# A change to a kernel

A Trainium2 kernel in raw Bass. Each change is traced through the code before it is run; then its result is given, and at the end why.

## The inputs

From the reference program:

~~~python
D_MODEL = 1024
BATCH = 1
SEQ = 1024
DEPTH = 2
DEC_BATCH = 8
DEC_SEQ = 1
PAST_LEN = 2048
PAGE_SIZE = 128
N_MEM = 256
MEM_HEADS = 4
MEM_HD = D_MODEL // MEM_HEADS
FOX_HEADS = 8
FOX_HD = 64
FOX_WIDTH = FOX_HEADS * FOX_HD
Q_BLOCK = 128
POOL_WINDOWS = (2, 4, 8, 16)
POOL_GROUPS = len(POOL_WINDOWS)
POOL_WIDTH = D_MODEL // 2
POOL_GC = POOL_WIDTH // POOL_GROUPS
POOL_BUF = max(POOL_WINDOWS) - 1
SSM_HEADS = 16
SSM_HD = 64
SSM_INNER = SSM_HEADS * SSM_HD
SSM_GROUPS = 2
SSM_STATE = 128
CONV_W = 4
SSM_CHUNK = 128
CONV_CH = SSM_INNER + 2 * SSM_GROUPS * SSM_STATE
GMLP_WIDTH = D_MODEL // 2
GMLP_GROUPS = 4
GMLP_GC = GMLP_WIDTH // GMLP_GROUPS
GMLP_CHUNK = 128
D_FF = -(-8 * D_MODEL // (3 * 256)) * 256
ALPHA = (2 * DEPTH) ** 0.25
BETA = (8 * DEPTH) ** -0.25
LN_EPS = 1e-5
N_AB = (DEPTH + 1) // 2
N_CD = DEPTH // 2
AB_IN = 3 * FOX_WIDTH + FOX_HEADS + POOL_WIDTH
AB_OUT = FOX_WIDTH + POOL_WIDTH
CD_IN = SSM_INNER + CONV_CH + SSM_HEADS + 2 * GMLP_WIDTH
~~~

The reference program's inputs, by name, type and shape:

~~~text
x_prompt: float32 [1, 1024, 1024]
x_sample: float32 [8, 1, 1024]
cache_fox_k: float32 [1, 160, 128, 8, 64]
cache_fox_v: float32 [1, 160, 128, 8, 64]
cache_fox_logf: float32 [1, 160, 128, 8]
state_pool: float32 [1, 8, 15, 512]
state_conv: float32 [1, 8, 3, 1536]
state_ssm: float32 [1, 8, 16, 64, 128]
cache_mem_k: float32 [2, 8, 256, 4, 256]
cache_mem_v: float32 [2, 8, 256, 4, 256]
page_table: int32 [8, 16]
mem_prompt: float32 [1, 256, 1024]
w_in_ab: float32 [1, 1024, 2056]
b_forget: float32 [1, 8]
w_pool: float32 [1, 4, 128, 128]
pool_scale: float32 [1, 512]
w_out_ab: float32 [1, 1024, 1024]
w_in_cd: float32 [1, 1024, 3600]
conv_w: float32 [1, 4, 1536]
conv_b: float32 [1, 1536]
dt_bias: float32 [1, 16]
a_log: float32 [1, 16]
d_skip: float32 [1, 16]
ssm_norm_w: float32 [1, 1024]
gmlp_ln_g: float32 [1, 512]
gmlp_ln_b: float32 [1, 512]
w_spatial: float32 [1, 4, 128, 128]
b_spatial: float32 [1, 4, 128]
w_out_cd: float32 [1, 1536, 1024]
ln_mix_g: float32 [2, 1024]
ln_mix_b: float32 [2, 1024]
w_xq: float32 [2, 1024, 1024]
w_xk: float32 [2, 1024, 1024]
w_xv: float32 [2, 1024, 1024]
w_xo: float32 [2, 1024, 1024]
ln_x_g: float32 [2, 1024]
ln_x_b: float32 [2, 1024]
w_gate: float32 [2, 1024, 2816]
w_up: float32 [2, 1024, 2816]
w_down: float32 [2, 2816, 1024]
ln_ff_g: float32 [2, 1024]
ln_ff_b: float32 [2, 1024]
~~~

## The kernel

This version passes the check below. Parts that the changes do not touch are left out, as marked.

~~~python
from contextlib import ExitStack
import concourse.bass as bass
from concourse import mybir
F32 = mybir.dt.float32
F32R = mybir.dt.float32r
I32 = mybir.dt.int32
ALU = mybir.AluOpType
ACT = mybir.ActivationFunctionType
AX = mybir.AxisListType
RMAX = bass.bass_isa.ReduceOp.max
RADD = bass.bass_isa.ReduceOp.add
ds = bass.ds
P = 128
D = 1024
DC = D // P
SEQ = 1024
NT = SEQ // P
DECB = 8
TOK = SEQ + DECB
# ... lines 20 to 22 left out
ALPHA = (2 * DEPTH) ** 0.25
LN_EPS = 1e-5
BIG = 1e30
FH, FD = 8, 64
FW = FH * FD
PAGE, NPG = 128, 16
# ... lines 29 to 31 left out
NMEM, MH, MD = 256, 4, 256
SH, SD, SN, SG = 16, 64, 128, 2
SI = SH * SD
# ... lines 35 to 40 left out
def hybrid_step(nc, A, O):
    with ExitStack() as ctx:
        sems = {}
        def sem(name):
            if name not in sems:
                sems[name] = ctx.enter_context(nc.semaphore(name))
            return sems[name]
        def sb(name, shape, dt=F32, at=None):
            return (at or ctx).enter_context(nc.sbuf_tensor(name, shape, dt))
# ... lines 50 to 60 left out
        raw_w = sb("raw_w", [P, 2, DC, P])
        under_w = ExitStack()
        beside_halves = sb("beside_halves", [P, 2, DC, P], F32, under_w)
        head_too = sb("head_too", [P, 2, SEQ], F32, under_w)
# ... lines 65 to 93 left out
        dskip = sb("dskip", [P, DC])
# ... lines 95 to 98 left out
        xs_area = ExitStack()
        xs = sb("xs", [P, 2, DC, TOK], F32R, xs_area)
        rest = ExitStack()
# ... lines 102 to 111 left out
        rest = ExitStack()
# ... lines 113 to 115 left out
        rest = ExitStack()
        v_by_sums = sb("v_by_sums", [P, 2, D], F32, rest)
        rest.close()
        rest = ExitStack()
# ... lines 120 to 140 left out
        xs_area = ExitStack()
# ... lines 142 to 152 left out
        vpage = sb("vpage", [P, 4, 2, FW], F32, xs_area)
        s_own = sb("s_own", [P, 2, FW], F32, xs_area)
        dlt_s = sb("dlt_s", [P, 4, DECB], F32, xs_area)
        xs_area.close()
        xs_area = ExitStack()
        mkv = sb("mkv", [P, 4, 2, D], F32, xs_area)
        qbx = sb("qbx", [P, 2, D], F32, xs_area)
        probx = sb("probx", [P, 2, D], F32, xs_area)
        pTx = sb("pTx", [P, 2, 2 * MH, P], F32, xs_area)
        qn_area = ExitStack()
        qn = sb("qn", [DECB, D], F32, qn_area)
        qn_area.close()
        smz = sb("smz", [P, DECB, 2, MH, DECB], F32, xs_area)
        xs_area.close()
        rest = ExitStack()
        sb("beside_xs", [P, 2, DC, TOK], F32R, rest)
        xbc = sb("xbc", [P, 12, TOK], F32, rest)
        acc = sb("acc", [P, 2, TOK], F32, rest)
# ... lines 171 to 177 stand in the diff
        dec_chunk = sb("dec_chunk", [P, SH, NT], F32, rest)
        ys = sb("ys", [P, DC, DECB], F32, rest)
        rest.close()
        rest = ExitStack()
        sb("beside_xs_too", [P, 2, DC, TOK], F32R, rest)
        sb("under_yd", [P, DC, TOK], F32, rest)
        yd_lo = sb("yd_lo", [P, 4, TOK], F32R, rest)
        rest.close()
        b_nat = work[:, 0:2].rearrange("p a (i n) -> p (a i) n", n=2 * SN)
        cbT = work[:, 2:4].rearrange("p g (i n) -> p g i n", n=P)
        xs_area = ExitStack()
        xdt = sb("xdt", [P, NT, SI], F32, xs_area)
# ... lines 190 to 195 stand in the diff
        xs_area = ExitStack()
        gv = sb("gv", [P, 4, TOK], F32, xs_area)
        gu = sb("gu", [P, 4, TOK], F32, xs_area)
        sst = sb("sst", [P, DECB, DC, SN], F32, xs_area)
        xs_area.close()
        xs_area = ExitStack()
        yd_hi = sb("yd_hi", [P, 4, TOK], F32R, xs_area)
        xs_area.close()
        ps = ctx.enter_context(nc.psum_tensor("ps", [P, 8, 512], F32))
# ... lines 205 to 208 left out
        STEPS = {
            "pe": ("colsT_ready", "gate_logits0", "gate_logits1", "gate_logits2", "gate_turned", "qT_ready", "lfT_ready", "gate_sums",
                    "gate_rowsT", "stateT_ready", "ulastT_ready", "s_natT_ready", "u_mapped0", "u_mapped1", "u_mapped2", "u_mapped3", "own_spread", "s_values_ready",
                    "convT_turned", "dt_logits0", "dt_logits1", "dt_logits2", "dt_turned", "dt_sums",
                    "dt_rowsT", "tailT_ready", "s_bcT_ready", "lastT_ready", "wmT_turned", "v_rowT"),
# ... lines 214 to 222 left out
        pe_steps, act_steps, dve_steps, pool_steps = (sem(f"{e}_steps") for e in ("pe", "act", "dve", "pool"))
        marked = {e: 0 for e in STEPS}
        def step(name):
            return next(names.index(name) + 1 for names in STEPS.values() if name in names)
        def mark(name):
            e = next(e for e, names in STEPS.items() if name in names)
            marked[e] += 1
            assert marked[e] == step(name), (name, marked[e])
            return 1
        w_loaded = [sem("w_loaded0"), sem("w_loaded1")]
        hi_ready, lo_ready, tile_done = sem("hi_ready"), sem("lo_ready"), sem("tile_done")
# ... lines 234 to 243 left out
        def load_tile(sp, s, g, src):
            sp.wait_ge(hi_ready, 2 * g - 1 + s)
            sp.wait_ge(lo_ready, 2 * g - 1 + s)
            sp.dma_start(raw_w[:, s], src).then_inc(w_loaded[s], 16)
        def load_pair(sp, g, src0, src1, nk=DC, first=False):
            for s, src in enumerate((src0, src1)):
                if not first:
                    sp.wait_ge(hi_ready, 2 * g - 1 + s)
                    sp.wait_ge(lo_ready, 2 * g - 1 + s)
                sp.dma_start(raw_w[:, s, 0:nk, :], src).then_inc(w_loaded[s], 16)
        def split_hi(act, s, g, first=False):
            act.wait_ge(w_loaded[s], 16 * (g + 1))
            if not first:
                act.wait_ge(tile_done, 2 * g - 1 + s)
            act.copy(spl_w[:, s, 0], raw_w[:, s]).then_inc(hi_ready, 1)
        def split_lo(dve, s, g):
            dve.wait_ge(hi_ready, 2 * g + s + 1)
            dve.tensor_tensor(spl_w[:, s, 1], raw_w[:, s], spl_w[:, s, 0].bitcast(F32),
                              ALU.subtract).then_inc(lo_ready, 1)
        def product_tile(pe, s, g, act_in, nk=DC, n=NB, width=TB, first=False, split=None):
            pe.wait_ge(lo_ready, 2 * g + s + 1)
# ... lines 265 to 275 left out
            mm.then_inc(tile_done, 1)
        def product_pair(pe, g, act_in, split):
            for s in range(2):
                pe.wait_ge(lo_ready, 2 * g + s + 1)
                pe.wait_ge(set_free[s], g)
            for k in range(DC):
                pe.wait_ge(split[0], split[1] + k + 1)
                for s in range(2):
# ... lines 284 to 287 left out
                    if k == DC - 1:
                        mm.then_inc(tile_done, 1)
# ... lines 290 to 297 left out
        G0, G1, at = {}, {}, 0
# ... lines 299 to 303 left out
        COL = {"ln_mix_g": 0, "ln_mix_b": 16, "ln_x_g": 32, "ln_x_b": 48, "ln_ff_g": 64,
# ... lines 305 to 313 left out
        def chain(eng, name):
            s, n = sem(name + "_chain"), chains.setdefault(name, [0])
            def then(ins):
                n[0] += 1
                ins.then_inc(s, 1)
                eng.wait_ge(s, n[0])
            return then
# ... lines 321 to 420 left out
        def sp_stream(sp, name, src, nk=DC, skip=0):
# ... lines 422 to 551 left out
        def act_ab_in(act):
            def evac_to(c0, scale):
                def evac(s, i, g):
                    act.activation(blocks(chunk(proj, c0 + 2 * i + s)), ps_set[s], ACT.Copy,
                                   scale=scale).then_inc(set_free[s], 1)
# ... lines 557 to 655 left out
        def dve_gate_sums(dve):
# ... lines 657 to 659 left out
            within, total = ps[:, 6, 0:n].rearrange("p (n h) -> p h n", h=FH), gate(2, FH)
# ... lines 661 to 782 left out
        def act_pool(act):
# ... lines 784 to 787 left out
            for g in range(4):
# ... lines 789 to 791 left out
                act.activation(proj[:, 12 + g, 0:SEQ], y_ps[g % 2], ACT.Copy,
                               scale=col("pool_scale", g)).then_inc(sem("pool_copied"), 1)
            act.wait_ge(sem("pool_products"), 5)
            for g in range(4):
                ins = act.activation(proj[:, 12 + g, SEQ:TOK], ps[:, 0, DECB * g:DECB * (g + 1)], ACT.Copy,
                                     scale=col("pool_scale", g))
# ... lines 798 to 896 left out
        page_loaded = [sem(f"page_loaded{slot}") for slot in range(4)]
        pages_used = sem("pages_used")
        N_STEP = DECB * NPG // 2
# ... lines 900 to 955 left out
        def dve_sample_softmax(dve):
# ... lines 957 to 959 left out
            past = sc[:, :, :, 0:NPG]
# ... lines 961 to 1020 left out
        def dve_sample_out(dve):
            dve.wait_ge(pe_steps, step("s_values_ready"))
            p_new = ps[:, 7, 128:192].rearrange("p (b c r) -> p r c b", b=DECB, r=2)
            for r in range(2):
                rs = slice(FD * r, FD * (r + 1))
                ins = dve.tensor_tensor(s_new[rs], proj[rs, 8:12, SEQ:TOK], p_new[rs, r], ALU.mult)
# ... lines 1027 to 1154 left out
        def dve_residual(alpha, ln=None, scaled=None):
            def evac(s, i, g):
# ... lines 1157 to 1159 left out
                if scaled:
                    scaled(dve.tensor_tensor(blocks(gated[s]), ps_set[s], blocks(rstd), ALU.mult))
                    ins = dve.tensor_tensor(chunk(x, 2 * i + s), chunk(x, 2 * i + s), gated[s], ALU.add)
                elif alpha:
                    ins = dve.scalar_tensor_tensor(out=xm, in0=xm, scalar=ALPHA, in1=ps_set[s], op0=ALU.mult, op1=ALU.add)
                else:
                    ins = dve.tensor_tensor(xm, xm, ps_set[s], ALU.add)
# ... lines 1167 to 1221 left out
        def act_norm_stats(act, ln):
# ... lines 1223 to 1227 left out
            for t in range(NB):
                act.wait_ge(sem("ln_dve_step"), n + t + 1)
                ins = act.activation(third(sum_sq, t), third(sum_sq, t), ACT.Ln, bias=eps[:, 0:1])
# ... lines 1231 to 1264 left out
        LN_G, LN_B = [], []
# ... lines 1266 to 1465 left out
        def act_cross(act, L):
# ... lines 1467 to 1472 left out
            for i in range(NT + 2):
                if i < NT:
# ... lines 1475 to 1478 left out
                    for h in range(MH):
                        m = MH * (i % 2) + h
                        act.activation(probx[:, i % 2, NMEM * h:NMEM * (h + 1)],
                                       ps[:, 2 * (i % 2) + h // 2, NMEM * (h % 2):NMEM * (h % 2 + 1)], ACT.Exp,
                                       bias=nmax[:, m:m + 1], accum_out=rsum[:, m:m + 1]).then_inc(sem("x_exp"), 1)
# ... lines 1484 to 1499 left out
        def dve_cross(dve, L, hi0):
            N0 = NT * L
            then = chain(dve, "dve")
            def keys(b):
                dve.wait_ge(sem(f"mkv_loaded{b % 4}"), 16 * (3 * L + b // 4 + 1))
                dve.wait_ge(sem(f"q_row_loaded{b % 2}"), 16 * (DECB // 2 * (L + 1) + b // 2 + 1))
                for a in range(2):
                    for h in range(MH):
                        kv = mkv[:, b % 4, a, MD * h:MD * (h + 1)]
                        ins = dve.tensor_tensor_reduce(kv, kv, qbx[:, b % 2, MD * h:MD * (h + 1)], 1.0, 0.0,
# ... lines 1510 to 1544 left out
            for b in range(DECB):
                ins = dve.tensor_tensor(smz[:, b, :, :, b], smx[:, b], smr[:, 3, b].unsqueeze(1).to_broadcast([P, 2, MH]), ALU.mult)
# ... lines 1547 to 1628 left out
        LAST = 3 * DEPTH - 1
# ... lines 1630 to 1638 left out
        def act_last_norm(act):
            act_norm_stats(act, LAST)
            for k in range(DC):
                act.wait_ge(sem("ln_shifted"), DC * LAST + k + 1)
                act.activation(x[:, k], x[:, k], ACT.Identity, bias=cols[:, LN_B[LAST] + k:LN_B[LAST] + k + 1],
                               scale=cols[:, LN_G[LAST] + k:LN_G[LAST] + k + 1]).then_inc(sem("ln_x"), 1)
# ... lines 1645 to 1669 left out
        acs_d = scratch("acs_d", [SH, SEQ])
# ... lines 1671 to 1710 left out
        def act_cd_in(act):
            def spill(name):
                c0, m0, func = SPILL[name]
                def evac(s, i, g):
# ... lines 1715 to 1718 left out
                    act.activation(blocks(acc[:, s]), ps_set[s], func).then_inc(set_free[s], 1)
                    act.wait_ge(set_free[s], g + 1)
                    act.dma_start(spill_d[ds(c0 + 2 * i + s, 1)].rearrange("a p n -> (a p) n"), acc[:, s]).then_inc(spilled[s], 16)
# ... lines 1722 to 1724 left out
            act.copy(convT[:], ps[:, 7, 0:288].rearrange("p (c b j) -> p c b j", c=12, b=DECB)).then_inc(act_steps, mark("convT_ready"))
# ... lines 1726 to 1731 left out
            def conv_out(c, s):
                settle(act, 5 - s)
                act.wait_ge(sem("conv_sum"), c + 1)
                act.activation(chunk(xbc, c), acc[:, s], ACT.Silu).then_inc(sem("conv_done"), 1)
            g0 = G0["cd_xbc"]
            def body(i, first=False):
                for s in range(2):
                    g, c = g0 + i, 2 * i + s
                    split_hi(act, 1 - s, g + s)
                    act.wait_ge(tile_done, 2 * g + s + 1)
                    settle(act, s)
                    act.activation(blocks(chunk(xbc, c)), ps_set[s], ACT.Copy).then_inc(sem("raw_ready"), 1)
# ... lines 1744 to 1748 left out
                    act.activation(blocks(acc[:, s]), ps_set[s], ACT.Identity,
                                   bias=cols[:, ds(COL["conv_b"] + c, 1)],
                                   scale=cols[:, ds(COL["conv_w"] + 36 + c, 1)]).then_inc(set_free[s], 1)
# ... lines 1752 to 1757 left out
        def dve_cd_in(dve):
# ... lines 1759 to 1764 left out
            def taps(s, i, g):
# ... lines 1766 to 1769 left out
                dve.tensor_copy(tail[:, ds(c, 1)].rearrange("p a n -> p (a n)"), raw[:, SEQ - CONVW + 1:TOK]).then_inc(sem("tail_ready"), 1)
                for j in range(1, CONVW):
# ... lines 1772 to 1775 left out
                    dve.scalar_tensor_tensor(out=acc[:, s, j:SEQ], in0=raw[:, 0:SEQ - j], scalar=w, in1=acc[:, s, j:SEQ],
                                             op0=ALU.mult, op1=ALU.add).then_inc(sem("tap_done"), 1)
                    st = convT[:, ds(c, 1), :, CONVW - 1 - j].rearrange("p a b -> p (a b)")
                    dve.scalar_tensor_tensor(out=acc[:, s, SEQ:TOK], in0=st, scalar=w, in1=acc[:, s, SEQ:TOK],
                                             op0=ALU.mult, op1=ALU.add).then_inc(sem("tap_done"), 1)
# ... lines 1781 to 1786 left out
        def dve_dt(dve):
            then = chain(dve, "dve")
            dve.wait_ge(act_steps, step("dt_ln"))
            log1p_fix(dve, then, gate(1, SH), gate(2, SH), gate(3, SH), gate(4, SH))
            then(dve.scalar_tensor_tensor(out=dt_n, in0=dt_n, scalar=0.0, in1=gate(2, SH), op0=ALU.max, op1=ALU.add))
            dve.scalar_tensor_tensor(out=gate(1, SH), in0=dt_n, scalar=-1.0, in1=h_vec[:, 2].unsqueeze(1).to_broadcast([P, NT + 1, SH]),
                                     op0=ALU.mult, op1=ALU.mult).then_inc(dve_steps, mark("da_ready"))
        def dve_dt_sums(dve):
            then = chain(dve, "dve")
            n = NT * SH
# ... lines 1797 to 1804 stand in the diff
            pe.wait_ge(sem("tail_ready"), 12)
            for c in range(12):
                mm = pe.transpose(ps[0:CONVW - 1 + DECB, 3 + c // 4, P * (c % 4):P * (c % 4 + 1)], tail[:, c], ident[:])
            mm.then_inc(pe_steps, mark("tailT_ready"))
            pe.wait_ge(sem("conv_done"), 12)
            pe.wait_ge(set_free[0], G1["cd_gv"])
            for c in range(4):
                mm = pe.transpose(ps[0:DECB, 0, P * c:P * (c + 1)], xbc[:, 8 + c, SEQ:TOK], ident[:])
            mm.then_inc(pe_steps, mark("s_bcT_ready"))
            pe.wait_ge(act_steps, step("dt_token_rows"))
            for q in range(4):
                g, i0 = q // 2, 4 * (q % 2)
                if q >= 2:
                    pe.wait_ge(sem("cb_ready"), q - 1)
                for i in range(i0, i0 + 4):
                    cols_ = slice(P * i, P * (i + 1))
                    mm = pe.matmul(ps[:, 6 + q % 2, P * (i - i0):P * (i - i0 + 1)], xbc[:, 8 + g, cols_], xbc[:, 10 + g, cols_],
# ... lines 1822 to 1824 left out
            for i in range(NT):
# ... lines 1826 to 1833 left out
                mm.then_inc(sem("xT_nat"), 1)
        def act_cd_prep(act):
            act_token_rows(act, "dt", SH)
            act.dma_start(acs_d.rearrange("h (i p) -> (h i) p", p=P), token_rows).then_inc(sem("cd_rows_out"), 16)
            s_decay = gate(4, SH)[0:DECB, NT]
            act.activation(s_decay, gate(1, SH)[0:DECB, NT], ACT.Exp).then_inc(act_steps, mark("s_decay_ready"))
# ... lines 1840 to 1843 left out
            act.wait_ge(dve_steps, step("dec_diff"))
            act.activation(dec_end[:], dec_end[:], ACT.Exp).then_inc(sem("dec_ready"), 1)
            act.activation(dec_chunk[:], ends[:], ACT.Exp).then_inc(sem("dec_ready"), 1)
            act.wait_ge(tile_done, 2 * G1["cd_gv"])
            act.wait_ge(pe_steps, step("tailT_ready"))
            act.copy(ctail[:].rearrange("p (a n) -> p a n", a=3), ps[0:CONVW - 1 + DECB, 3:6, :]).then_inc(act_steps, mark("ctail_ready"))
# ... lines 1850 to 1853 left out
            act.copy(bc_row[:], ps[0:DECB, 0, :]).then_inc(act_steps, mark("s_bc_ready"))
            act.wait_ge(act_steps, step("s_bc_ready"))
            act.dma_start(bc_d, bc_row[:]).then_inc(sem("cd_rows_out"), 16)
            for i in range(NT):
                act.wait_ge(sem("xT_nat"), i + 1)
                act.copy(b_nat[:, i], ps[:, 4 + i % 2, 0:2 * SN]).then_inc(sem("b_nat_ready"), 1)
        def dve_cd_prep(dve):
            for q in range(4):
                g, i0 = q // 2, 4 * (q % 2)
# ... lines 1863 to 1869 stand in the diff
                dve.tensor_tensor(xdt[:, i].rearrange("p (h d) -> p h d", h=SH),
                                  ps[:, b:b + 2, :].rearrange("p a (h d) -> p (a h) d", d=SD),
                                  dt_n[:, i].unsqueeze(2).to_broadcast([P, SH, SD]), ALU.mult).then_inc(sem("xdt_ready"), 1)
        def sp_cd_prep(sp):
            sp.wait_ge(sem("cd_rows_out"), 64)
            for w in range(2):
                for r in range(2):
                    sp.dma_start(sdt[SD * r:SD * (r + 1), w],
                                 sd_d[w].rearrange("(c r) b -> r c b", r=2)[r:r + 1].to_broadcast([SD, DC, DECB])).then_inc(sem("sdt_in"), 16)
            sp.wait_ge(sem("stored"), 16 * N_STORED_CD)
            sp.sem_inc(sem("cd_rows_stored"), 1)
        def pool_states(pool):
# ... lines 1882 to 1884 left out
            for i in range(NT):
                pool.wait_ge(sem("xdt_ready"), i + 1)
                if i >= 2:
                    pool.wait_ge(sem("state_products"), i - 1)
                pool.tensor_tensor(acc[:, i % 2, 0:SI].rearrange("p (h d) -> p h d", h=SH), xdt[:, i].rearrange("p (h d) -> p h d", h=SH),
                                   dec_end[:, i].unsqueeze(2).to_broadcast([P, SH, SD]), ALU.mult).then_inc(sem("weighed"), 1)
        def dve_states(dve):
            then = chain(dve, "dve")
# ... lines 1893 to 1898 stand in the diff
                                           dec_chunk[:, :, i].unsqueeze(2).to_broadcast([P, SH, SD]), ALU.mult))
                dve.wait_ge(sem("state_products"), i + 1)
                b = 4 + 2 * (i % 2)
                src = ps[:, b:b + 2, :].rearrange("p a (h d) -> p (a h) d", d=SD)
                if i:
                    dve.tensor_tensor(h, h, src, ALU.add).then_inc(sem("state_ready"), 1)
                else:
                    dve.tensor_copy(h, src).then_inc(sem("state_ready"), 1)
        def pe_states(pe):
            pe.wait_ge(sem("b_nat_ready"), NT)
            pe.wait_ge(act_steps, step("dt_token_rows"))
            pe.wait_ge(sem("cb_ready"), 4)
            for i in range(NT):
# ... lines 1912 to 1914 left out
                for g in range(SG):
                    mm = pe.matmul(ps[:, 4 + 2 * (i % 2) + g, :], b_nat[:, i, SN * g:SN * (g + 1)], acc[:, i % 2, 512 * g:512 * (g + 1)],
                                   start=True, stop=True)
                mm.then_inc(sem("state_products"), 1)
            pe.wait_ge(sem("state_ready"), NT)
            pe.wait_ge(sem("xdt_ready"), NT)
            for c in range(DC):
                mm = pe.transpose(ps[:, 4 + c // 4, P * (c % 4):P * (c % 4 + 1)], hprev[:, NT - 1, P * c:P * (c + 1)], ident[:])
            mm.then_inc(pe_steps, mark("lastT_ready"))
# ... lines 1924 to 2033 stand in the diff
        first_w = xbc[:, 9, GW:GW + 4]
        first_b = xbc[:, 9, GW + 4:GW + 8]
        s_tmp = xbc[:, 9, GW + 8:GW + 40].rearrange("p (g b) -> p g b", g=4)
        v_row = xbc[0:DECB, 10, 0:GW]
        bcb = flat.rearrange("p (b n) -> p b n", b=DECB)
        rstd, gated = xbc[:, 8], (xbc[:, 9], xbc[:, 10])
        def z_of(c):
            return gu[:, c] if c < 4 else acc[:, c % 2]
        w_out_y = square(A["w_out_cd"][0, 0:SI])
# ... lines 2043 to 2057 stand in the diff
            sp.wait_ge(sem("yd_lo"), 4)
            sp.dma_start(gu[:], spill_d[0:4].rearrange("c p n -> p c n")).then_inc(sem("gmlp_in"), 16)
            sp_stream(sp, "cd_out_d", w_out_d, nk=4, skip=1)
            load_pair(sp, G0["cd_out_y"], *w_out_y(0))
            sp.wait_ge(sem("sst_done"), DECB)
            for c in range(4, DC):
                if c >= 6:
                    sp.wait_ge(sem("y_gated"), c - 1)
                sp.dma_start(z_of(c), spill_d[c]).then_inc(sem(f"row_loaded{c % 2}"), 16)
        def pe_gmlp(pe):
            pe.wait_ge(sem("y_ready"), DC)
# ... lines 2069 to 2083 left out
            for c in range(4):
                mm = pe.transpose(ps[0:DECB, 7, P * c:P * (c + 1)], gv[:, c, SEQ:TOK], ident[:])
# ... lines 2086 to 2093 left out
            for i in range(NT):
                if i + 1 < NT:
                    turn(i + 1)
                pe.wait_ge(sem("v_nat"), i + 1)
                if i >= 2:
                    pe.wait_ge(sem("sg_used"), i - 1)
                for g in range(4):
# ... lines 2101 to 2108 stand in the diff
                    act.wait_ge(sem("g_sq_used"), k - 1)
                act.activation(acc[:, k % 2], gv[:, k], ACT.Square).then_inc(sem("gv_sq"), 1)
            act.wait_ge(sem("g_sq_used"), 4)
            act.activation(blocks(wv[0]), ps_set[0], ACT.Square, scale=1.0 / GW).then_inc(act_steps, mark("g_mean_sq"))
            act.wait_ge(dve_steps, step("g_var"))
            act.activation(wv[1], wv[1], ACT.Sqrt, bias=eps[:, 0:1]).then_inc(act_steps, mark("g_std"))
            for k in range(4):
                act.wait_ge(sem("g_shift"), 1 + k + 1)
                act.activation(gv[:, k], gv[:, k], ACT.Identity, bias=col("gmlp_ln_b", k), scale=col("gmlp_ln_g", k)).then_inc(sem("v_ready"), 1)
            act.wait_ge(pe_steps, step("v_rowT"))
            act.copy(v_row, ps[0:DECB, 7, :]).then_inc(act_steps, mark("v_row_ready"))
            act.wait_ge(act_steps, step("v_row_ready"))
            act.dma_start(O["gmlp_v_sample"][0, :, 0, :], v_row).then_inc(sem("v_row_stored"), 16)
            for i in range(NT):
# ... lines 2123 to 2125 left out
                act.copy(acc[:, i % 2, 0:GW], ps[:, i % 2, :]).then_inc(sem("v_nat"), 1)
        def dve_gmlp(dve):
            then = chain(dve, "dve")
            dve.wait_ge(act_steps, step("g_mean_sq"))
            dve.scalar_tensor_tensor(out=blocks(wv[1]), in0=ps_set[1], scalar=1.0 / GW, in1=blocks(wv[0]),
                                     op0=ALU.mult, op1=ALU.subtract).then_inc(dve_steps, mark("g_var"))
# ... lines 2132 to 2135 left out
            for k in range(4):
                then(dve.tensor_tensor(gv[:, k], gv[:, k], wv[1], ALU.mult))
                dve.wait_ge(sem("g_shift"), 1 + k)
                dve.tensor_tensor(gv[:, k], gv[:, k], wv[2], ALU.add).then_inc(sem("g_shift"), 1)
            dve.wait_ge(pe_steps, step("wmT_turned"))
            dve.tensor_tensor(wmT, ps[:, 6, :].rearrange("p (g n) -> p g n", g=4),
                              causal[:].unsqueeze(1).to_broadcast([P, 4, P]), ALU.mult).then_inc(dve_steps, mark("wmT_ready"))
# ... lines 2143 to 2146 left out
            dve.tensor_tensor(gu[:, :, SEQ:TOK], gu[:, :, SEQ:TOK], s_tmp, ALU.mult).then_inc(sem("yd_ready"), 1)
# ... lines 2148 to 2154 left out
        def act_sample_state(act):
            act.wait_ge(sem("yd_ready"), NT + 1)
            for k in range(4):
                act.copy(yd_hi[:, k], gu[:, k]).then_inc(sem("yd_hi"), 1)
# ... lines 2159 to 2164 left out
            for b in range(DECB):
# ... lines 2166 to 2169 left out
                for c in range(DC):
                    ins = act.activation(acc[:, b % 2, SN * c:SN * (c + 1)], bcb[:, b, SN * (c // 4):SN * (c // 4 + 1)], ACT.Copy,
                                         scale=sdt[:, 0, c, b:b + 1])
                ins.then_inc(sem("outer_ready"), 1)
            store(DECB - 2)
            store(DECB - 1)
        def dve_sample_state(dve):
            then = chain(dve, "dve")
            dve.wait_ge(sem("sdt_in"), 64)
            dve.tensor_tensor(sdt[:, 0], sdt[:, 0], xbc[:, 0:DC, SEQ:TOK], ALU.mult).then_inc(dve_steps, mark("xdt_s"))
            dve.wait_ge(sem("v_row_stored"), 16)
            for k in range(4):
                dve.wait_ge(sem("yd_hi"), k + 1)
                dve.tensor_tensor(yd_lo[:, k], gu[:, k], yd_hi[:, k].bitcast(F32), ALU.subtract).then_inc(sem("yd_lo"), 1)
            dve.wait_ge(sem("sst_in"), 16)
            residual = dve_residual(True)
            for b in range(DECB):
# ... lines 2187 to 2191 left out
                for c in range(DC):
                    ins = dve.scalar_tensor_tensor(out=sst[:, b, c], in0=sst[:, b, c], scalar=sdt[:, 1, c, b:b + 1],
                                                   in1=acc[:, b % 2, SN * c:SN * (c + 1)], op0=ALU.mult, op1=ALU.add)
                then(ins)
                for c in range(DC):
                    ins = dve.tensor_tensor_reduce(acc[:, b % 2, SN * c:SN * (c + 1)], sst[:, b, c],
                                                   bcb[:, b, SN * (2 + c // 4):SN * (3 + c // 4)], 1.0, 0.0, ALU.mult, ALU.add,
                                                   ys[:, c, b:b + 1])
                ins.then_inc(sem("sst_done"), 1)
# ... lines 2201 to 2205 left out
        def dve_gate(dve):
            g0 = G0["cd_out_y"]
            for c in range(DC + 1):
                if c < DC:
                    if c < 4:
                        dve.wait_ge(sem("gmlp_in"), 96)
                    else:
                        dve.wait_ge(sem(f"row_loaded{c % 2}"), 16 * ((FH + SH) // 2 + (c - 4) // 2 + 1))
                    dve.tensor_tensor(xbc[:, c], xbc[:, c], z_of(c), ALU.mult).then_inc(sem("y_gated"), 1)
                if c:
                    dve.wait_ge(sem("xs_hi"), 3 * DC + c)
                    dve.wait_ge(sem("sst_stored"), 16 * DECB)
                    dve.scalar_tensor_tensor(out=xs[:, 1, c - 1], in0=xbc[:, c - 1], scalar=col("ssm_norm_w", c - 1),
                                             in1=xs[:, 0, c - 1].bitcast(F32), op0=ALU.mult, op1=ALU.subtract).then_inc(sem("xs_lo"), 1)
# ... lines 2220 to 2231 left out
            act.wait_ge(tile_done, 2 * G1["cd_out_d"])
# ... lines 2233 to 2244 left out
        def pe_gate(pe):
# ... lines 2246 to 2259 left out
            mm.then_inc(tile_done, 1)
# ... lines 2261 to 2312 left out
        def _(pe):
# ... lines 2314 to 2318 left out
            for L in range(DEPTH):
                if L == 0:
                    pe_stream(pe, "ab_out", xs, split=(sem("xs_lo"), DC))
                else:
# ... lines 2323 to 2329 left out
                    pe_stream(pe, "cd_out_d", (yd_hi, yd_lo), nk=4, split=(sem("yd_lo"), 0))
# ... lines 2331 to 2343 left out
        def _(act):
# ... lines 2345 to 2350 left out
            act_load_c(act, 0)
            act_load_c(act, 1)
            act_pool(act)
            act_attention(act)
            for L in range(DEPTH):
                if L == 0:
                    act_stream(act, "ab_out", act_square(0))
# ... lines 2358 to 2364 stand in the diff
                    act_gate(act)
                    act_stream(act, "cd_out_y", act_square(3), ahead=True)
                act_memory_turn(act, L)
                act_norm_stats(act, 3 * L)
                act_memory(act, L, 3 * L)
                act_xq(act, L)
                act_cross(act, L)
# ... lines 2372 to 2439 left out
~~~

## The check

Each version is built for the chip and then run in the instruction-level simulator with its race detector on. The run must end, and the outputs must be finite and agree with the reference within bounds. A version can fail by a data race, a semaphore race, a deadlock, NaN or inf, wrong values, a read of memory that it has not written, or a refusal by the build. The simulator fills memory that was never written with NaN and refuses most reads of bytes that still belong to an earlier tile. The race detector takes semaphore waits and drains, with what follows from them, as order. Queue order serves between TensorE's matmuls and transposes, except in the row-tile case below; on another engine it does not order a compute instruction's write after an earlier compute instruction's read, whatever the distance. It also counts as data races, when nothing orders them, two engines on one PSUM bank and 32-partition quadrant, reads included; two matmuls from different row tiles of one tiling mode into one bank and quadrant; and two Pool instructions in which different Q7 cores both read or both write the same 16 partitions, the cores being counted from each operand's start partition. A wait on an engine's compute instruction covers its earlier compute instructions. Most reads of SBUF or PSUM bytes last written under another tensor's name are refused, padding included.

## Change 1, to the kernel above

~~~diff
--- before.py
+++ after.py
@@ -171,7 +171,7 @@
         work = sb("work", [P, 4, 1024], F32, rest)
         tail = sb("tail", [P, 12, CONVW - 1 + DECB], F32, rest)
         convT = sb("convT", [P, 12, DECB, CONVW - 1], F32, rest)
-        acs_n = sb("acs_n", [P, NT, SH], F32, rest)
+        acs_neg = sb("acs_neg", [P, NT, SH], F32, rest)
         ends = sb("ends", [P, SH, NT], F32, rest)
         sdt = sb("sdt", [P, 2, DC, DECB], F32, rest)
         dec_end = sb("dec_end", [P, NT, SH], F32, rest)
@@ -190,6 +190,7 @@
         hprev = sb("hprev", [P, NT, SI], F32, xs_area)
         xs_area.close()
         xs_area = ExitStack()
+        under_rows = sb("under_rows", [P, 14, SI], F32, xs_area)
         bc_row = sb("bc_row", [DECB, 2 * SG * SN], F32, xs_area)
         ctail = sb("ctail", [CONVW - 1 + DECB, CCH], F32, xs_area)
         xs_area.close()
@@ -1797,8 +1798,8 @@
             dve.wait_ge(pe_steps, step("dt_sums"))
             dve.tensor_copy(gates[:, 2, 0:n].rearrange("p (h i) -> p h i", h=SH), ps[:, 6, 0:n].rearrange("p (i h) -> p h i", h=SH))
             dve.tensor_copy(ends[:], ps[:, 6, n:2 * n].rearrange("p (i h) -> p h i", h=SH))
-            then(dve.tensor_copy(acs_n[:], ps[:, 6, 0:n].rearrange("p (i h) -> p i h", h=SH)))
-            dve.tensor_tensor(dec_end[:], ends[:].rearrange("p h i -> p i h"), acs_n[:], ALU.subtract).then_inc(dve_steps, mark("dec_diff"))
+            then(dve.tensor_scalar(acs_neg[:], ps[:, 6, 0:n].rearrange("p (i h) -> p i h", h=SH), -1.0, None, ALU.mult))
+            dve.tensor_tensor(dec_end[:], ends[:].rearrange("p h i -> p i h"), acs_neg[:], ALU.add).then_inc(dve_steps, mark("dec_diff"))
         def pe_cd_prep(pe):
             pe.wait_ge(set_free[0], G1["cd_gv"])
             pe.wait_ge(set_free[1], G1["cd_gv"])
@@ -1863,7 +1864,6 @@
                 dve.wait_ge(sem("cb_products"), q + 1)
                 dve.tensor_tensor(cbT[:, g, i0:i0 + 4], ps[:, 6 + q % 2, :].rearrange("p (i n) -> p i n", n=P),
                                   causal[:].unsqueeze(1).to_broadcast([P, 4, P]), ALU.mult).then_inc(sem("cb_ready"), 1)
-            dve.wait_ge(sem("cd_rows_stored"), 1)
             for i in range(NT):
                 dve.wait_ge(sem("xT_nat"), i + 1)
                 b = 2 * (i % 2)
@@ -1893,6 +1893,8 @@
             dve.wait_ge(sem("dec_ready"), 2)
             for i in range(NT):
                 h = hprev[:, i].rearrange("p (h d) -> p h d", h=SH)
+                if i == NT - 2:
+                    dve.wait_ge(sem("cd_rows_stored"), 1)
                 if i:
                     dve.wait_ge(sem("state_ready"), i)
                     then(dve.tensor_tensor(h, hprev[:, i - 1].rearrange("p (h d) -> p h d", h=SH),
@@ -1924,110 +1926,120 @@
         def act_states(act):
             act.wait_ge(pe_steps, step("lastT_ready"))
             act.wait_ge(sem("state_products"), NT)
-            act.copy(work[:, 1], ps[:, 4:6, :].rearrange("p a n -> p (a n)")).then_inc(act_steps, mark("last_ready"))
+            act.copy(hprev[:, NT - 1], ps[:, 4:6, :].rearrange("p a n -> p (a n)")).then_inc(act_steps, mark("last_ready"))
             act.wait_ge(act_steps, step("last_ready"))
             act.dma_start(O["ssm_state_prompt"][0, 0].rearrange("(c r) p n -> (r p) c n", r=2),
-                          work[:, 1].rearrange("p (c n) -> p c n", c=DC)).then_inc(sem("last_stored"), 16)
-        halves = beside_halves[:, :, DC // 2:DC].rearrange("p a k n -> p a (k n)")
-        m_buf = [acc[:, 0, 0:SEQ], acc[:, 1, 0:SEQ], hprev[:, NT - 1], head_too[:, 0]]
-        ce_buf = [xbc[:, 8, 0:SEQ], xbc[:, 9, 0:SEQ], head_too[:, 1], halves]
-        def in_halves(ap, like):
-            return ap.rearrange("p (a n) -> p a n", a=2) if like is halves else ap
-        def ce_block(h, i):
-            ce = ce_buf[h % 4]
-            return ce[:, i // 4, P * (i % 4):P * (i % 4 + 1)] if ce is halves else ce[:, P * i:P * (i + 1)]
-        def tiled(ap):
-            return ap.rearrange("p (i n) -> p i n", n=P)
+                          hprev[:, NT - 1].rearrange("p (c n) -> p c n", c=DC)).then_inc(sem("last_stored"), 16)
+        def in_two(ap):
+            return ap.rearrange("p (a n) -> p a n", a=2)
+        def upper(t):
+            return t[:, :, DC // 2:DC].rearrange("p a k n -> p a (k n)")
+        m_buf = [in_two(head_too[:, 0]), upper(beside_halves), in_two(acc[:, 0, 0:SEQ]), in_two(acc[:, 1, 0:SEQ])]
+        row_buf = [upper(raw_w), in_two(head_too[:, 1]), in_two(work[:, 0]), in_two(work[:, 1])]
+        decay_buf = [xbc[:, 8, 0:SEQ], xbc[:, 9, 0:SEQ]]
+        def block_of(ap, i):
+            return ap[:, i // 4, P * (i % 4):P * (i % 4 + 1)]
+        def diag_ps(c):
+            return ps[:, 4 * (c % 2):4 * (c % 2) + 2, :]
+        def past_ps(c):
+            return ps[:, 4 * (c % 2) + 2:4 * (c % 2) + 4, :]
+        def seg_exp(h):
+            return 3 * (h // 2) + h % 2 + 1
+        def decay_exp(c):
+            return 3 * c + 3
+        def later_tokens(ap):
+            return ap.rearrange("p a n -> p (a n)")[:, P:SEQ]
         def sp_heads(sp):
-            sp.wait_ge(sem("state_products"), NT)
+            g = G0["cd_out_d"]
+            sp.wait_ge(hi_ready, 2 * g + 1)
+            sp.wait_ge(lo_ready, 2 * g + 1)
+            sp.wait_ge(tile_done, 2 * g)
             for h in range(SH):
-                if h == 1:
-                    sp.wait_ge(sem("last_stored"), 16)
-                if h >= 2:
-                    sp.wait_ge(sem("head_exp"), h - 1)
-                    sp.wait_ge(sem("head_diff"), h // 2)
-                sp.dma_start(work[:, h % 2], acs_d[h:h + 1, :].to_broadcast([P, SEQ])).then_inc(sem(f"row_loaded{h % 2}"), 16)
+                if h == 2:
+                    sp.wait_ge(sem("state_products"), NT)
+                if h >= 4:
+                    sp.wait_ge(sem("head_exp"), seg_exp(h - 4))
+                sp.dma_start(row_buf[h % 4], in_two(acs_d[h:h + 1, :].to_broadcast([P, SEQ]))).then_inc(page_loaded[h % 4], 16)
+                if h % 2:
+                    c = h // 2
+                    if c == 0:
+                        sp.wait_ge(sem("xT_nat"), NT)
+                        sp.wait_ge(sem("cb_ready"), 4)
+                    if c >= 2:
+                        sp.wait_ge(sem("y_ready"), c - 1)
+                    for r in range(2):
+                        sp.dma_start(decay_buf[c % 2][SD * r:SD * (r + 1)],
+                                     acs_d[2 * c + r:2 * c + r + 1, :].to_broadcast([SD, SEQ])).then_inc(sem(f"row_loaded{c % 2}"), 16)
+        def act_seg(act, h):
+            act.wait_ge(page_loaded[h % 4], 32 * N_STEP // 2 + 16 * (h // 4 + 1))
+            if h == 1:
+                act.wait_ge(lo_ready, 2 * G0["cd_out_d"] + 1)
+            if h >= 4:
+                act.wait_ge(sem("head_products"), h // 2 - 1)
+            for i in range(NT):
+                ins = act.activation(block_of(m_buf[h % 4], i), block_of(row_buf[h % 4], i), ACT.Exp, bias=acs_neg[:, i, h:h + 1])
+            ins.then_inc(sem("head_exp"), 1)
+        def act_decay(act, c):
+            act.wait_ge(sem(f"row_loaded{c % 2}"), 16 * (FH // 2 + 2 * (c // 2) + 2))
+            act.activation(decay_buf[c % 2], decay_buf[c % 2], ACT.Exp).then_inc(sem("head_exp"), 1)
         def act_heads(act):
-            then = chain(act, "act")
-            def e(h):
-                ce = ce_buf[h % 4]
-                act.wait_ge(sem(f"row_loaded{h % 2}"), 16 * (FH // 2 + h // 2 + 1))
-                if h >= 4:
-                    act.wait_ge(sem("head_products"), h - 3)
-                act.activation(ce, in_halves(work[:, h % 2], ce), ACT.Exp).then_inc(sem("head_exp"), 1)
-            def drop(h):
-                act.wait_ge(sem(f"row_loaded{h % 2}"), 16 * (FH // 2 + h // 2 + 1))
-                if h >= 4:
-                    act.wait_ge(sem("head_products"), h - 3)
-                for i in range(NT):
-                    b = slice(P * i, P * (i + 1))
-                    ins = act.activation(m_buf[h % 4][:, b], work[:, h % 2, b], ACT.Relu, bias=acs_n[:, i, h:h + 1], scale=-1.0)
-                then(ins)
             for c in range(SH // 2):
-                h = 2 * c
-                e(h)
-                drop(h + 1)
-                e(h + 1)
-                act.wait_ge(sem("head_diff"), c + 1)
-                act.activation(m_buf[h % 4], m_buf[h % 4], ACT.Exp).then_inc(sem("head_seg"), 1)
-                act.activation(m_buf[(h + 1) % 4], m_buf[(h + 1) % 4], ACT.Exp, scale=-1.0).then_inc(sem("head_seg"), 1)
+                act_seg(act, 2 * c)
+                act_seg(act, 2 * c + 1)
+                act_decay(act, c)
+                if c == 0:
+                    act_states(act)
         def dve_heads(dve):
-            dve.wait_ge(sem("state_products"), NT)
-            def diff(h):
-                dve.wait_ge(sem(f"row_loaded{h % 2}"), 16 * (FH // 2 + h // 2 + 1))
-                if h == 2:
-                    dve.wait_ge(pe_steps, step("lastT_ready"))
-                if h >= 4:
-                    dve.wait_ge(sem("head_products"), h - 3)
-                for i in range(NT):
-                    b = slice(P * i, P * (i + 1))
-                    ins = dve.tensor_scalar(m_buf[h % 4][:, b], work[:, h % 2, b], acs_n[:, i, h:h + 1], 0.0,
-                                            ALU.subtract, ALU.min)
-                ins.then_inc(sem("head_diff"), 1)
-            def decayed(h):
-                ce = ce_buf[h % 4]
-                dve.wait_ge(sem("head_exp"), h + 1)
-                dve.tensor_tensor(ce, ce, in_halves(xbc[:, 10 + h // (SH // SG), 0:SEQ], ce), ALU.mult).then_inc(sem("ce_ready"), 1)
+            then = chain(dve, "dve")
             def masked_in(h):
-                dve.wait_ge(sem("head_seg"), h + 1)
-                dve.tensor_tensor(tiled(m_buf[h % 4]), tiled(m_buf[h % 4]), cbT[:, h // (SH // SG)], ALU.mult).then_inc(sem("m_ready"), 1)
+                dve.wait_ge(sem("head_exp"), seg_exp(h))
+                m = m_buf[h % 4].rearrange("p a (i n) -> p a i n", n=P)
+                dve.scalar_tensor_tensor(out=m, in0=m, scalar=1.0,
+                                         in1=cbT[:, h // (SH // SG)].rearrange("p (a i) n -> p a i n", a=2),
+                                         op0=ALU.min, op1=ALU.mult).then_inc(sem("m_ready"), 1)
+            def past(c):
+                dve.wait_ge(sem("past_products"), c + 1)
+                dve.wait_ge(sem("head_exp"), decay_exp(c))
+                e = decay_buf[c % 2][:, P:SEQ]
+                dve.tensor_tensor(e, e, later_tokens(past_ps(c)), ALU.mult).then_inc(sem("y_part"), 1)
+            def within(c):
+                dve.wait_ge(sem("head_products"), c + 1)
+                dve.scalar_tensor_tensor(out=xbc[:, c, 0:SEQ], in0=xbc[:, c, 0:SEQ], scalar=dskip[:, c:c + 1],
+                                         in1=diag_ps(c).rearrange("p a n -> p (a n)"), op0=ALU.mult, op1=ALU.add).then_inc(sem("y_part"), 1)
             def y(c):
-                dve.wait_ge(sem("head_products"), 2 * c + 2)
-                b = 2 * (c % 4)
-                dve.scalar_tensor_tensor(out=xbc[:, c, 0:SEQ], in0=xbc[:, c, 0:SEQ], scalar=dskip[:, c:c + 1],
-                                         in1=ps[:, b:b + 2, :].rearrange("p a n -> p (a n)"),
-                                         op0=ALU.mult, op1=ALU.add).then_inc(sem("y_ready"), 1)
-            diff(0)
+                dve.wait_ge(sem("y_part"), 2 * c + 2)
+                dve.tensor_tensor(xbc[:, c, P:SEQ], xbc[:, c, P:SEQ], decay_buf[c % 2][:, P:SEQ], ALU.add).then_inc(sem("y_ready"), 1)
             for c in range(SH // 2):
-                decayed(2 * c)
-                decayed(2 * c + 1)
                 masked_in(2 * c)
-                if c + 1 < SH // 2:
-                    diff(2 * c + 2)
+                if c:
+                    within(c - 1)
                 masked_in(2 * c + 1)
                 if c:
                     y(c - 1)
+                past(c)
+            within(SH // 2 - 1)
             y(SH // 2 - 1)
         def pe_heads(pe):
+            def past(c):
+                if c == 1:
+                    pe.wait_ge(act_steps, step("last_ready"))
+                if c >= 2:
+                    pe.wait_ge(sem("y_ready"), c - 1)
+                for i in range(1, NT):
+                    mm = pe.matmul(block_of(past_ps(c), i), hprev[:, i - 1, P * c:P * (c + 1)],
+                                   xbc[:, 10 + 2 * c // (SH // SG), P * i:P * (i + 1)], start=True, stop=True)
+                mm.then_inc(sem("past_products"), 1)
+            past(0)
             for c in range(SH // 2):
-                if c == 2:
-                    pe.wait_ge(act_steps, step("last_ready"))
-                if c >= 4:
-                    pe.wait_ge(sem("y_ready"), c - 3)
-                pe.wait_ge(sem("ce_ready"), 2 * c + 2)
                 pe.wait_ge(sem("m_ready"), 2 * c + 2)
-                def of(i, h):
-                    return ps[SD * (h % 2):SD * (h % 2 + 1), 2 * (c % 4) + i // 4, P * (i % 4):P * (i % 4 + 1)]
                 for i in range(NT):
-                    for h in (2 * c, 2 * c + 1):
-                        mm = pe.matmul(of(i, h), xdt[:, i, SD * h:SD * (h + 1)], m_buf[h % 4][:, P * i:P * (i + 1)],
-                                       start=True, stop=(i == 0))
-                    if i:
-                        for h in (2 * c, 2 * c + 1):
-                            mm = pe.matmul(of(i, h), hprev[:, i - 1, SD * h:SD * (h + 1)], ce_block(h, i),
-                                           start=False, stop=True)
-                            if i == NT - 1:
-                                mm.then_inc(sem("head_products"), 1)
+                    for r in range(2):
+                        h = 2 * c + r
+                        mm = pe.matmul(block_of(diag_ps(c)[SD * r:SD * (r + 1)], i), xdt[:, i, SD * h:SD * (h + 1)],
+                                       block_of(m_buf[h % 4], i), start=True, stop=True)
+                mm.then_inc(sem("head_products"), 1)
+                if c + 1 < SH // 2:
+                    past(c + 1)
         w_sp = xbc[:, 9, 0:GW].rearrange("p (g n) -> p g n", g=4)
         wmT = xbc[:, 8, 0:GW].rearrange("p (g n) -> p g n", g=4)
         b_sp = xbc[:, 8, GW:2 * GW].rearrange("p (g n) -> p g n", g=4)
@@ -2043,15 +2055,17 @@
         w_out_d = square(A["w_out_cd"][0, SI:SI + GW])
         gv_in = [sem("gv_in0"), sem("gv_in1")]
         def sp_gmlp(sp):
-            sp.wait_ge(sem("head_products"), SH)
+            sp.wait_ge(sem("head_products"), SH // 2)
             for k in range(2):
                 sp.dma_start(gv[:, 2 * k:2 * k + 2], spill_d[12 + 2 * k:14 + 2 * k].rearrange("c p n -> p c n")).then_inc(gv_in[k], 16)
             sp.dma_start(gu[:], spill_d[8:12].rearrange("c p n -> p c n")).then_inc(sem("gmlp_in"), 16)
+            sp.wait_ge(sem("y_ready"), DC)
             sp.dma_start(w_sp, A["w_spatial"][0].rearrange("g t s -> t g s")).then_inc(sem("gmlp_in"), 16)
             sp.dma_start(b_sp.rearrange("p g n -> p (g n)"), A["b_spatial"][0].rearrange("g n -> (g n)").unsqueeze(0).to_broadcast([P, GW])).then_inc(sem("gmlp_in"), 16)
             with nc.allow_non_contiguous_dma(reason="8 values"):
                 sp.dma_start(first_w, A["w_spatial"][0, :, 0, 0:1].rearrange("g a -> a g").to_broadcast([P, 4])).then_inc(sem("gmlp_in"), 16)
                 sp.dma_start(first_b, A["b_spatial"][0, :, 0:1].rearrange("g a -> a g").to_broadcast([P, 4])).then_inc(sem("gmlp_in"), 16)
+            sp.wait_ge(sem("last_stored"), 16)
             sp.dma_start(sst[:].rearrange("p b c n -> p (b c) n"), A["state_ssm"][0].rearrange("b (c r) p n -> (r p) (b c) n", r=2)).then_inc(sem("sst_in"), 16)
             sp.wait_ge(sem("g_shift"), 1 + 4)
             sp.dma_start(bcb, bc_d.rearrange("b n -> (b n)").unsqueeze(0).to_broadcast([P, DECB * GW])).then_inc(sem("bcb_in"), 16)
@@ -2101,8 +2115,7 @@
                     mm = pe.matmul(ps[:, 4 + i % 2, P * g:P * (g + 1)], acc[:, i % 2, P * g:P * (g + 1)], wmT[:, g], start=True, stop=True)
                 mm.then_inc(sem("sg_ready"), 1)
         def act_gmlp(act):
-            act.wait_ge(sem("m_ready"), SH)
-            act.wait_ge(sem("head_products"), SH)
+            act.wait_ge(sem("head_products"), SH // 2)
             for k in range(4):
                 act.wait_ge(gv_in[k // 2], 16)
                 if k >= 2:
@@ -2358,7 +2371,6 @@
                 else:
                     act_cd_in(act)
                     act_cd_prep(act)
-                    act_states(act)
                     act_heads(act)
                     act_gmlp(act)
                     act_sample_state(act)
~~~

### Trace

1. The hunks in diff order:
   - `acs_n` becomes `acs_neg`, with the same shape.
   - `under_rows` [P,14,SI] is added below `bc_row` and `ctail` in `xs_area`.
   - `dve_dt_sums` stores the negated sum and adds it.
   - `dve.wait_ge(sem("cd_rows_stored"), 1)` moves from before the `xdt` loop to `i == NT - 2` of the `hprev` loop.
   - `act_states` copies into `hprev[:, NT - 1]` and moves inside `act_heads`.
   - The head pipeline is rewritten: `m_buf`, `row_buf`, `decay_buf`, all eight PSUM banks, and semaphores `head_exp`, `m_ready`, `past_products`, `head_products`, `y_part`, `y_ready`, `page_loaded`, `row_loaded`.
   - `sp_gmlp` and `act_gmlp` change thresholds to `SH // 2`, and waits on `y_ready` and `last_stored` are added.

2. Sign of `acs_neg`. The decay was `ends - acs_n` and is now `ends + (-acs)`, which is equal. `tensor_scalar` from PSUM bank 6 into fp32 SBUF is a legal VectorE read, and `then(...)` waits before the add reads it. The bias `acs_neg[:, i, h:h+1]` gives exp(row - acs). This closes.

3. Placement of `under_rows`, in bytes per partition from the base of `xs_area`. `xs` is 2*8*1032*4 = 66048. The printed allocations show `xs_area.close()`, then `rest` opens with `beside_xs` of the same 66048, and `xbc` comes next. Thus `xbc` begins at 66048. After `rest.close()`, `xs_area` reopens at the same base:
   - `xdt` is 8*1024*4 = 32768, at 0 to 32768.
   - `hprev` is 32768, at 32768 to 65536.
   - `gv`, `gu` and `sst` are 16512 + 16512 + 32768 = 65792.
   All of these stay under 66048.

4. The new set is `under_rows` 14*1024*4 = 57344, so it covers 0 to 57344, which is `xdt` plus `hprev` rows 0 to 5. `bc_row` [8, 1024] takes 4096, from 57344 to 61440, exactly `hprev` row 6. `ctail` is [11, CCH] with CONV_CH = 1024 + 2*2*128 = 1536, so 6144 bytes, from 61440 to 67584. Row 7 of `hprev` ends at 65536. The gap up to `xbc` ends at 66048. Does `ctail` then run into `xbc`? 67584 - 66048 = 1536 bytes, or 384 floats, on partitions 0 to 10. That range is `xbc[0:11, 0, 0:384]`.

5. Is `xbc` live there when `ctail` is written? The write is `act.copy(ctail[:].rearrange("p (a n) -> p a n", a=3), ps[0:CONVW - 1 + DECB, 3:6, :])`. It writes all 1536 columns, the last 384 included. It follows `act_cd_in`, which has put the Silu results into every chunk of `xbc` through `act.activation(chunk(xbc, c), acc[:, s], ACT.Silu)`. Chunk 0 holds head inputs by then. No printed line writes chunk 0 again before it is read. In the old layout `ctail` lay at 4096 to 10240, inside `xdt`, and touched nothing of `xbc`.

6. The readers. `xT_nat` counts the turns of x whose results `xdt` takes from `ps[:, b:b + 2, :]`; the transpose lines themselves are left out. `b_nat` is copied from banks 4 and 5, which the `ctail` copy also reads, so a race-free earlier version must hold those PE writes behind that copy, though the wait is in unprinted lines. A printed reader exists regardless: `within(0)` reads `in0=xbc[:, c, 0:SEQ]` with c = 0. It waits on `head_products` 1, whose PE work needs `xdt_ready` and `state_ready`.

7. Is `within(0)` ordered after the `ctail` write? PE needs `m_ready` 2 for `head_products` 1, and that needs `head_exp` 2. `act_heads` issues those exps after `act_cd_prep`, and a wait on an engine's compute instruction covers its earlier compute instructions. So the ACT `ctail` copy is complete before this DVE read. The read therefore finds bytes last written under the name `ctail`, and this is refused. If the name were ignored, tail rows would stand in place of x for tokens 0 to 383 on 11 channels.

8. The moved wait. `bc_row` and `ctail` no longer touch `xdt` or `hprev` rows 0 to 5. Row 6 is first written at i = 6 = NT - 2, behind `cd_rows_stored`. The placement matches rows 6 and 7 but leaves the spill into `xbc` unguarded and unrestored.

9. PSUM in the heads. Diag uses banks 0,1 or 4,5 and past uses 2,3 or 6,7. `past(0)` follows PE's `xdt_ready` NT wait in `pe_states`. `past(1)` waits for `last_ready`. `past(c)` for c >= 2 waits for `y_ready` c - 1. Diag(2) waits for `m_ready` 6, and `masked_in(5)` is issued after `within(0)`, which closes banks 0,1.

10. Counts. `head_exp` runs seg 1, seg 2, decay 3 per pair, matching `seg_exp` and `decay_exp`. Each `row_loaded` semaphore starts at 4 DMAs and gains two per c on its parity, reaching 12 = (FH + SH) // 2, which `dve_gate` expects. The `page_loaded` base of 1024 depends on left-out loads.

11. Is the unclamped exp an overflow? On masked tokens row - acs is positive, and an inf would become 1 by `op0=ALU.min`, then 0 by the mask in `cbT`. Whether it occurs depends on input values that are not printed, and it comes later than or beside the first x turns.

12. `act_states` overwrites `hprev[:, 7]` only after `lastT_ready`, and heads read rows 0 to 6 only. `sst` waits for `last_stored`. This closes.

13. Ranking. The `ctail` spill into `xbc[0:11, 0, 0:384]` is certain on every schedule, and the first ordered read of chunk 0 meets another tensor's bytes. The possible inf is uncertain. The forecast is a refused read of overlaid bytes. An unordered read in the left-out transposes, which would be a race, is the less likely form.

Verdict before the run: it reads memory that it has not written, or goes out of bounds (chance of passing: 5 in 100).

### Result

The version produced NaN or inf.

~~~text
NonfiniteError: dt.float32@work_set:[[4096, 128], [1, 128]]_acted has 232 nonfinite elements, 1.416015625%
~~~

## Trying a fix

Step 11 names this fault. 16384 elements, 232 nonfinite, are one 128 by 128 block; row step 4096 is `work`, the input of `act_seg` for `h % 4` of 2 or 3. `Exp` itself overflows on masked tokens, so the difference must be clamped before it.

~~~diff
--- before.py
+++ after.py
@@ -1972,4 +1972,6 @@
                                      acs_d[2 * c + r:2 * c + r + 1, :].to_broadcast([SD, SEQ])).then_inc(sem(f"row_loaded{c % 2}"), 16)
         def act_seg(act, h):
+            then = chain(act, "act")
+            m = m_buf[h % 4]
             act.wait_ge(page_loaded[h % 4], 32 * N_STEP // 2 + 16 * (h // 4 + 1))
             if h == 1:
@@ -1978,6 +1980,8 @@
                 act.wait_ge(sem("head_products"), h // 2 - 1)
             for i in range(NT):
-                ins = act.activation(block_of(m_buf[h % 4], i), block_of(row_buf[h % 4], i), ACT.Exp, bias=acs_neg[:, i, h:h + 1])
-            ins.then_inc(sem("head_exp"), 1)
+                ins = act.activation(block_of(m, i), block_of(row_buf[h % 4], i), ACT.Identity, bias=acs_neg[:, i, h:h + 1])
+            then(ins)
+            then(act.activation(m, m, ACT.Relu, scale=-1.0))
+            act.activation(m, m, ACT.Exp, scale=-1.0).then_inc(sem("head_exp"), 1)
         def act_decay(act, c):
             act.wait_ge(sem(f"row_loaded{c % 2}"), 16 * (FH // 2 + 2 * (c // 2) + 2))
~~~

`Relu` of the negated difference is at least 0, so `Exp` with scale -1 gives at most 1; causal values are unchanged. `chain` orders the three passes, and `head_exp` keeps its count. Step 4's spill should not follow: `bc_row` has 512 columns, 2048 bytes, so `ctail`, likely 6144 bytes, ends at 65536. The remaining risk is a later fault in pairs the failing run never reached. Chance of passing: 82 in 100.

The patched version passed the check.

The run confirms the clamp before `Exp`; it was not run on a chip. The patch cures the fault. It gives up the change's single fused pass: three chained ScalarE passes stand in `act_seg`, and `op0=ALU.min` is now redundant. "Must be clamped" says too much: masked elements only need a finite value, since `cbT` zeroes them. That `work` was the input stays likely. The 6144 bytes need no "likely": the printed copy into `ctail` fills each row from three banks of 512 fp32 columns.

## Why change 1 failed

The rule is the check's own: NaN or inf is a failure, and the run shows it applied to an intermediate result, before any mask. Before the change every segment's exponent was held at or below 0 ahead of `ACT.Exp`, by `ACT.Relu` with `scale=-1.0` or by `ALU.subtract, ALU.min`.

For the chip, min(inf, 1) = 1 times a masked 0 would be harmless by arithmetic; whether exp returns inf there was not run.

The trace in hindsight. The forecast was wrong, through a wrong cause. Step 4 decided it: "`bc_row` [8, 1024] takes 4096". `2 * SG * SN` is 2*2*128 = 512, so 2048 bytes. `bc_row` covers 57344 to 59392 and `ctail` 59392 to 65536, the exact end of `hprev`, so nothing reaches `xbc`.

Step 5's "4096 to 10240" should be 2048 to 8192. Step 7's "bytes last written under the name `ctail`" is false, since `ctail` misses chunk 0. Step 8's "spill into `xbc`" is 0 bytes, and step 13's "certain on every schedule" falls with it. The patched version leaves that layout as it was and passes.

Step 11 had the true suspicion but set it aside on unprinted input values, and the result settles that doubt. Steps 6 and 10 rested partly on left-out lines.

To carry over. When a clamp moves from before an exponential to after it, check the exponential's own output on elements that a later mask discards, because this check also fails on a nonfinite intermediate result. Recompute each product of shape constants before blaming a layout.
